# A change to a kernel

A Trainium2 kernel in raw Bass. Each change is traced through the code before it is run; then its result is given, and at the end why.

## The inputs

From the reference program:

~~~python
D_MODEL = 1024
BATCH = 1
SEQ = 512
DEPTH = 2
NORM_EPS = 1e-6
N_BUCKETS = 32
MAX_DISTANCE = 128
N_ATTN_HEADS = 8
SSM_HEADS = 8
SSM_HEAD_DIM = 64
SSM_D_INNER = SSM_HEADS * SSM_HEAD_DIM
SSM_GROUPS = 2
SSM_STATE = 128
SSM_CONV = 4
SSM_CHUNK = 128
SSM_CONV_CH = SSM_D_INNER + 2 * SSM_GROUPS * SSM_STATE
DSA_HEADS = N_ATTN_HEADS
DSA_HEAD_DIM = 64
IDX_HEADS = 4
IDX_DIM = 64
DSA_TOPK = 256
DSA_Q_BLOCK = 128
EVEN_SPLITS = (SSM_D_INNER, SSM_CONV_CH, SSM_HEADS, DSA_HEADS * DSA_HEAD_DIM, DSA_HEAD_DIM, DSA_HEAD_DIM, IDX_HEADS * IDX_DIM, IDX_DIM, IDX_HEADS)
EVEN_COLS = sum(EVEN_SPLITS)
EVEN_MIX = SSM_D_INNER + DSA_HEADS * DSA_HEAD_DIM
NSA_HEADS = N_ATTN_HEADS
NSA_KV_GROUPS = 2
NSA_HEAD_DIM = 128
NSA_KV_DIM = NSA_KV_GROUPS * NSA_HEAD_DIM
CMP_BLOCK = 32
CMP_STRIDE = 16
SEL_BLOCK = 64
SEL_TOPN = 16
WINDOW = 512
NSA_Q_BLOCK = 32
ODD_SPLITS = (NSA_HEADS * NSA_HEAD_DIM,) + (NSA_KV_DIM,) * 6 + (3 * NSA_HEADS,)
ODD_COLS = sum(ODD_SPLITS)
~~~

The reference program's inputs, by name, type and shape:

~~~text
x: float32 [1, 512, 1024]
rel_bias: float32 [32, 8]
attn_norm: float32 [2, 1024]
ffn_norm: float32 [2, 1024]
even_w_in: float32 [1, 1024, 2508]
even_conv_w: float32 [1, 4, 1024]
even_conv_b: float32 [1, 1024]
even_dt_bias: float32 [1, 8]
even_a_log: float32 [1, 8]
even_d_skip: float32 [1, 8]
even_ssm_norm: float32 [1, 512]
even_q_norm: float32 [1, 64]
even_k_norm: float32 [1, 64]
even_w_out: float32 [1, 1024, 1024]
odd_w_in: float32 [1, 1024, 2584]
odd_q_norm: float32 [1, 128]
odd_kc_norm: float32 [1, 128]
odd_ks_norm: float32 [1, 128]
odd_kw_norm: float32 [1, 128]
odd_cmp_pos_k: float32 [1, 32, 128]
odd_cmp_pos_v: float32 [1, 32, 128]
odd_cmp_k_w1: float32 [1, 4096, 128]
odd_cmp_k_w2: float32 [1, 128, 128]
odd_cmp_v_w1: float32 [1, 4096, 128]
odd_cmp_v_w2: float32 [1, 128, 128]
odd_w_out: float32 [1, 1024, 1024]
moe_router_group: float32 [2, 1024, 4]
moe_router_expert: float32 [2, 4, 1024, 8]
moe_w_gate: float32 [2, 32, 1024, 512]
moe_w_up: float32 [2, 32, 1024, 512]
moe_w_down: float32 [2, 32, 512, 1024]
~~~

## The kernel

This version passes the check below. Parts that the changes do not touch are left out, as marked.

~~~python
from contextlib import ExitStack, contextmanager
import numpy as np
import concourse.bass as bass
from concourse import mybir
F32 = mybir.dt.float32
BF16 = mybir.dt.bfloat16
I32 = mybir.dt.int32
ALU = mybir.AluOpType
ACT = mybir.ActivationFunctionType
AX = mybir.AxisListType
P = 128
SEQ, DM = 512, 1024
NT = SEQ // P
KD = DM // P
EPS = 1e-6
NEG = -1e30
CLAMP = 1e20
TAKEN = -3e38
NB, HEADS = 32, 8
BIAS_W = 2 * SEQ
TW = SEQ + P * (NT - 1)
SH, SD, SN, SG = 8, 64, 128, 2
DI = SH * SD
XBC = DI + 2 * SG * SN
CT = XBC // P
TAPS = 4
HD = 64
IH, ID = 4, 64
TOPK = min(256, SEQ // 4)
# ... lines 30 to 37 left out
O_DT, O_K, O_V = IH, IH + SH, IH + SH + HD
TOK = O_V + HD
EVEN_COLS = C_IW + IH
OG, OD = 2, 128
HPG = HEADS // OG
CB, CS = 32, 16
NC = (SEQ - CB) // CS + 1
# ... lines 45 to 49 left out
MG, EPG = 4, 8
# ... lines 51 to 53 left out
CAP = 64
# ... lines 55 to 66 left out
O_HT = O_X + NT * DM
O_ROWS = O_HT + KD * SEQ
# ... lines 69 to 85 left out
class Chain:
# ... lines 87 to 98 left out
    def enter(self, i, per_trip):
        self.term, self.start, self.per = i * per_trip, self.n, per_trip
    def leave(self, trips):
        assert self.n - self.start == self.per, (self.n - self.start, self.per)
        self.n, self.term = self.start + trips * self.per, None
COUNTS_ON = {
# ... lines 105 to 115 stand in the diff
    "m_cnt": ("ix_mm", 12), "m_routed": ("selm", 3),
}
def past(name):
# ... lines 119 to 122 left out
    def sb(self, name, shape, dt=F32):
        return self.ctx.enter_context(self.nc.sbuf_tensor(name, shape, dt))
# ... lines 125 to 131 left out
def split(ap, *dims):
    names = "abcd"[:len(dims)]
    return ap.rearrange(f"p ({' '.join(names)}) -> p {' '.join(names)}", **dict(zip(names, dims)))
def build(nc, ins, out):
    ctx = ExitStack()
    with ctx:
        ctx.enter_context(nc.allow_non_contiguous_dma(reason="small parameters, channels onto partitions"))
        env = Env(nc, ctx)
        sb, S = env.sb, env.s
        dram = lambda name, shape: nc.dram_tensor(name, shape, F32, kind="Internal").ap()
        arena = sb("arena", [P, ARENA])
        bank = [ctx.enter_context(nc.psum_tensor(f"bank{n}", [P, 512], F32)) for n in range(8)]
        def at(off, *dims):
            n = int(np.prod(dims))
            return split(arena[:, off:off + n], *dims) if len(dims) > 1 else arena[:, off:off + n]
        bias_row_d = dram("bias_row_d", [HEADS, BIAS_W])
        y_d = [dram(f"y_d{n}", [2 * NA, 512]) for n in range(2)]
        ident = sb("ident", [P, P])
        identb = sb("identb", [P, P], BF16)
        ones = sb("ones", [P, P])
        tri = sb("tri", [P, P])
# ... lines 153 to 179 left out
        hT = at(O_HT, KD, SEQ)
# ... lines 181 to 206 left out
        def turn_pe(pe, tag, src, ready, then=None):
# ... lines 208 to 222 left out
        def turn_evac(eng, tag, dst, i, half):
# ... lines 224 to 226 left out
            ins_ = nc.vector.tensor_copy(d, b) if half else nc.scalar.activation(d, b, ACT.Copy)
# ... lines 228 to 231 left out
        TILE_PAIRS = ((0, NT - 1), tuple(range(1, NT - 1)))
        TILES = [i for pair in TILE_PAIRS for i in pair]
        score_bank = [bank[0], bank[1], bank[6], bank[7]]
        class Attention:
# ... lines 236 to 266 left out
                eng.wait_ge(self.sem(f"copied_{u['copy']}"), u["copied"])
# ... lines 268 to 277 left out
                    if "src" in u and u["tile"] == i:
# ... lines 279 to 290 left out
            def turn(self, pe, u):
# ... lines 292 to 294 left out
                if "m" in u:
                    pe.wait_ge(self.sem("ex"), u["a"] + 1)
                    for kt, w in self.tiles(u):
                        mm = nc.tensor.transpose(b[0:w, kt * P:(kt + 1) * P],
# ... lines 299 to 304 stand in the diff
            def values(self, pe, u):
                self.copied(pe, u)
                if u["b"] == 0:
# ... lines 308 to 326 left out
            def copy_out(self, eng, u):
# ... lines 328 to 336 left out
                ins_ = nc.scalar.activation(d, s_, ACT.Copy) if u["copy"] == "act" else nc.vector.tensor_copy(d, s_)
                ins_.then_inc(self.sem(f"copied_{u['copy']}"), 1)
# ... lines 339 to 350 left out
            def dve(self, dve, link):
                N = len(self.seq)
                for t in range(N + 5):
                    if t < N and "m" in self.seq[t]:
# ... lines 355 to 359 left out
                        ins_ = nc.vector.tensor_tensor_reduce(
                            out=self.p[:, u["a"] % 4, 0:L], in0=score_bank[u["a"] % 4][:, 0:L], in1=u["bias"],
                            scale=-1.0, scalar=3e38, op0=ALU.add, op1=ALU.min, accum_out=negm)
                        if u.get("clamp"):
                            link(ins_)
                            ins_ = nc.vector.tensor_scalar(negm, negm, CLAMP, None, ALU.min)
# ... lines 366 to 480 left out
        def mix_turn_out(eng, nt, i, half):
# ... lines 482 to 484 left out
            ins_ = nc.vector.tensor_copy(d, b) if half else nc.scalar.activation(d, b, ACT.Copy)
# ... lines 486 to 500 left out
        T = at(e0, HEADS, TW); e0 += HEADS * TW
        xbcT = at(e0, CT, SEQ + TAPS - 1)
        xtok = at(e0, NT, DI)
        btok = at(e0 + NT * DI, NT, SG * SN)
        state = at(e0 + NT * (DI + SG * SN), DI)
        y_t = at(e0 + NT * (DI + SG * SN) + DI, DI)
        e0 += CT * (SEQ + TAPS - 1)
        O_XBCS = e0
        xbcS = at(e0, CT, SEQ); e0 += CT * SEQ
        z = at(e0, NT, DI); e0 += NT * DI
        O_QROWS = e0
        qrows = at(e0, NT, HEADS * HD); e0 += NT * HEADS * HD
        eqT = at(e0, 4, SEQ); e0 += 4 * SEQ
        k2 = at(e0, SEQ); e0 += 2 * SEQ
        kvd = at(e0, NT, TOK); e0 += NT * TOK
        selm = split(arena[:, e0:e0 + NT * SEQ // 2].bitcast(BF16), NT, SEQ); e0 += NT * SEQ // 2
        O_SCORE = e0
        score = at(e0, NT - 1, SEQ); e0 += (NT - 1) * SEQ
        iqT = at(e0, 2, SEQ); ik2 = at(e0 + 2 * SEQ, SEQ); e0 += 4 * SEQ
        O_EW = e0
# ... lines 521 to 533 stand in the diff
        yjunk = at(O_SS + 3584, DI)
        e_wo = [hT, at(2 * EW + KD * 512, KD, 512)]
        relu = at(O_ROWS, 4, SEQ)
        rows_m = at(O_ROWS, 2, NT, DI)
        mixT = at(2 * EW, KD, SEQ)
        table = at(O_QROWS, BIAS_W)
        brow = at(O_QROWS + BIAS_W, BIAS_W)
        relb = sb("relb", [NB + 1, HEADS])
        conv_w = sb("conv_w", [P, TAPS, CT])
        conv_b = sb("conv_b", [P, CT])
        dt_bias = sb("dt_bias", [P, SH]); a_log = sb("a_log", [P, SH]); d_skip = sb("d_skip", [P, SH])
        head_gain = sb("head_gain", [P, 2])
# ... lines 546 to 552 stand in the diff
        EV_CHUNKS = [[(C_IQ, EVEN_COLS - C_IQ)], [(C_XBC, 512)], [(C_XBC + 512, 512)], [(C_Z, DI)], [(C_Q, HEADS * HD)]]
        W_TOK = IH * ID + ID
        J_IQ, J_IK, J_KV, J_XBC, J_Z, J_Q, J_END = 0, 2, 3, 5, 13, 17, 21
        CHUNK_JOBS = [J_XBC, J_XBC + 4, J_Z, J_Q, J_END]
        SC = [(i, h) for i in range(1, NT) for h in range(IH)]
        def load_chunk(sp, c, chunks, src, bufs, tag, done_jobs):
# ... lines 559 to 562 left out
            for c0, n in chunks[c]:
                sp.dma_start(bufs[c % nbuf][:, :, off:off + n],
                             src[:, c0:c0 + n].rearrange("(k p) c -> p k c", p=P)).then_inc(S(f"{tag}_w{c}"), 16)
                off += n
        def even_sp(sp):
# ... lines 568 to 579 left out
            for k in range(TAPS):
                sp.dma_start(conv_w[:, k, :],
                             ins["even_conv_w"][0, k].rearrange("(c p) -> p c", p=P)).then_inc(S("par_in"), 16)
            for t_, name in ((dt_bias, "even_dt_bias"), (a_log, "even_a_log"), (d_skip, "even_d_skip")):
                sp.dma_start(t_[:], bcast_rows(ins[name][0], SH)).then_inc(S("par_in"), 16)
            for n, name in enumerate(("even_q_norm", "even_k_norm")):
                for half in range(2):
                    sp.dma_start(head_gain[half * HD:(half + 1) * HD, n:n + 1],
                                 ins[name][0].rearrange("(p c) -> p c", c=1)).then_inc(S("par_in"), 16)
            sp.wait_ge(S("brow"), 2)
            sp.dma_start(bias_row_d, brow[0:HEADS, :]).then_inc(S("bias_out"), 16)
            sp.wait_ge(S("bias_out"), 16)
            load_bias(sp, "T_in0")
            for c in range(2, 5):
                load_chunk(sp, c, EV_CHUNKS, w_in, ew, "ep", CHUNK_JOBS)
            sp.wait_ge(S("ep_mm"), J_Q)
            sp.dma_start(ssm_gain, bcast_rows(ins["even_ssm_norm"][0], DI)).then_inc(S("ssm_gain_in"), 16)
            sp.wait_ge(S("ep_mm"), J_END)
            sp.dma_start(e_wo[0], ins["even_w_out"][0, :, 0:512].rearrange("(k p) c -> p k c", p=P)).then_inc(S("eo_w0"), 16)
            sp.wait_ge(S("ssm_row"), NT)
            sp.wait_ge(S("qk_turned"), 1)
            sp.dma_start(e_wo[1], ins["even_w_out"][0, :, 512:1024].rearrange("(k p) c -> p k c", p=P)).then_inc(S("eo_w1"), 16)
        def load_bias(sp, done):
            src = bass.AP(bias_row_d.tensor, 0, [[1, P], [BIAS_W, HEADS], [1, TW]])
            sp.dma_start(T, src).then_inc(S(done), 16)
        def even_pe(pe):
# ... lines 606 to 608 left out
            def job(n, mms):
                if n >= 4:
                    pe.wait_ge(S("ep_ev"), n - 3)
                for mm_args in mms:
                    for k in range(KD):
                        o, l, r = mm_args(k)
                        mm = nc.tensor.matmul(o, l, r, start=(k == 0), stop=(k == KD - 1))
                mm.then_inc(S("ep_mm"), 1)
            def channels(n, w, c0, hTk=hT):
                b = bank[n % 4]
                job(n, [lambda k: (b[:, :], w[:, k, c0:c0 + P], hT[:, k, :])])
            def tokens(n, w, tiles, cols):
                b = bank[n % 4]
                job(n, [lambda k, i=i, s=s: (b[:, s * cols:(s + 1) * cols], hT[:, k, i * P:(i + 1) * P], w[:, k, 0:cols])
                        for s, i in enumerate(tiles)])
# ... lines 624 to 640 left out
            for j in range(2):
                b2 = bank[(J_KV + j) % 4]
                job(J_KV + j, [lambda k, i=2 * j + t_, t_=t_: (b2[:, t_ * TOK:(t_ + 1) * TOK], hT[:, k, i * P:(i + 1) * P],
                                                              ew[0][:, k, W_TOK:W_TOK + TOK]) for t_ in range(2)])
            def index_scores(i):
                if i == 1:
                    pe.wait_ge(S("ep_ev"), J_IK + 1)
                    pe.wait_ge(S("brow"), 2)
                for h in range(IH):
                    u = (i - 1) * IH + h
                    if u >= 4:
                        pe.wait_ge(S("ix_relu"), u - 3)
                    L, r = (i + 1) * P, slice((h % 2) * ID, (h % 2 + 1) * ID)
                    nc.tensor.matmul(bank[4 + u % 4][:, 0:L], iqT[r, h // 2, i * P:(i + 1) * P], ik2[r, 0:L],
                                     start=True, stop=True).then_inc(S("ix_mm"), 1)
            for c in range(2):
                pe.wait_ge(S(f"ep_w{1 + c}"), 16)
                for j in range(4):
# ... lines 659 to 751 stand in the diff
                turn_evac(act, "n0", hT, i, 0)
            for half in range(2):
                act.wait_ge(S("bias_mm"), half + 1)
                nc.scalar.activation(brow[0:HEADS, half * 512:(half + 1) * 512], bank[4 + half][0:HEADS, :],
                                     ACT.Copy).then_inc(S("brow"), 1)
            def ev(n, dst, src, scale=1.0):
                act.wait_ge(S("ep_mm"), n + 1)
                return nc.scalar.activation(dst, src, ACT.Copy)
            for j in range(2):
                ev(J_IQ + j, iqT[:, j, :], bank[J_IQ + j][:, :]).then_inc(S("ep_ev"), 1)
            ev(J_IK, ik2, bank[J_IK % 4][:, :]).then_inc(S("ep_ev"), 1)
            for j in range(2):
                n = J_KV + j
                ev(n, kvd[:, 2 * j:2 * j + 2, :], split(bank[n % 4][:, 0:2 * TOK], 2, TOK)).then_inc(S("ep_ev"), 1)
            turned(act, "n0")
            def score_relus(i):
                for h in range(IH):
# ... lines 769 to 772 left out
                    nc.scalar.activation(relu[:, u % 4, 0:L], bank[4 + u % 4][:, 0:L], ACT.Relu,
                                         scale=float(ID * IH) ** -0.5).then_inc(S("ix_relu"), 1)
            act.wait_ge(S("pads"), 1)
            for c in range(CT):
# ... lines 777 to 779 left out
                ev(n, xbcT[:, c, TAPS - 1:], bank[n % 4][:, :]).then_inc(S("ep_ev"), 1)
                if c == 0:
                    act.wait_ge(S("par_in"), 16 * 12)
                    act.wait_ge(S("bias_out"), 16)
                if c >= 2:
                    act.wait_ge(S("conv"), c - 1)
                act.wait_ge(S("ep_ev"), n + 1)
# ... lines 787 to 798 stand in the diff
                for c in range(2 * i, 2 * i + 2):
                    act.wait_ge(S("conv"), c + 1)
# ... lines 801 to 838 stand in the diff
            steps = 0
            def c(ins_):
                nonlocal steps
                steps += 1
                ins_.then_inc(S("pool_const"), 1)
            g_ = nc.gpsimd
            c(g_.memset(ident[:], 0.0)); c(g_.memset(ones[:], 1.0)); c(g_.memset(onesb[:], 1.0)); c(g_.memset(tri[:], 1.0))
# ... lines 846 to 869 left out
            pool.wait_ge(S("par_in"), 16 * 12)
            g_.tensor_scalar(head_gain[:, 0:1], head_gain[:, 0:1], HD ** -0.5, None, ALU.mult).then_inc(S("hgain"), 1)
            sums = 0
            for c in range(CT):
                pool.wait_ge(S("taps"), TAPS * (c + 1))
                for k in range(1, TAPS):
                    ins_ = g_.tensor_tensor(xbcS[:, c, :], xbcS[:, c, :], tap[c % 2][:, k - 1, :], ALU.add)
                    if k < TAPS - 1:
                        sums += 1
                        ins_.then_inc(S("tap_sum"), 1)
                        pool.wait_ge(S("tap_sum"), sums)
                ins_.then_inc(S("conv"), 1)
            def head_norm(n, sums):
                pool.wait_ge(S("ssq"), n + 1)
                g_.tensor_scalar(sums, sums, 1.0 / HD, EPS, ALU.mult, ALU.add).then_inc(S("ssq_ms"), 1)
# ... lines 885 to 897 stand in the diff
        def even_dve(dve, link):
            v_ = nc.vector
            for i in range(NT):
# ... lines 901 to 906 stand in the diff
                sc = score[:, i - 1, 0:L]
# ... lines 908 to 1015 stand in the diff
        def flat(ap):
            return ap.rearrange("p a b -> p (a b)")
        def even_weigh(a, pool, u):
            return nc.gpsimd.tensor_tensor(a.coef[:, u["m"] % 4, :], a.sums[:, u["m"] % 4, :], minus1[:, 0:2], ALU.pow)
        def even_finish(a, dve, link, u):
            o = rows_m[:, 1, u["i"], u["j"] * 2 * HD:(u["j"] + 1) * 2 * HD]
            return nc.vector.tensor_tensor(split(o, 2, HD), split(bank[4 + u["m"] % 2][:, 0:2 * HD], 2, HD),
# ... lines 1023 to 1030 stand in the diff
                r = slice(q * HD, (q + 1) * HD)
                units.append(dict(L=L, D=HD, paired=True, q=eqT[r, j, i * P:(i + 1) * P], k=k2[r, 0:L], bias=tile_bias(2 * j + q, i),
                                  v=lambda kt: kvd[:, kt, O_V:O_V + HD], copy=("act", "dve")[q]))
                if i:
                    units[q]["mask"] = selm[:, i, 0:L]
            return units
# ... lines 1037 to 1045 stand in the diff
        oqT = at(o0, HEADS, SEQ); o0 += HEADS * SEQ
        O_KROWS = o0
        krows = at(o0, 2, NT, OKV); o0 += 2 * NT * OKV
# ... lines 1049 to 1054 left out
        blk = [at(o0 + q * OG * CB * NC, CB, OG * NC) for q in range(2)]
# ... lines 1056 to 1102 left out
        def odd_pe(pe):
# ... lines 1104 to 1112 left out
            def tokens(n, w, i, cols):
                job(n, [(bank[n % 4][:, 0:cols], lambda k: hT[:, k, i * P:(i + 1) * P], lambda k: w[:, k, 0:cols])])
# ... lines 1115 to 1280 left out
            def scale_queries(half):
                dve.wait_ge(S("oss_rstd"), past("oss_rstd") + 2 + half)
                for i in range(NT):
                    q_ = split(rows[:, i, half * 512:(half + 1) * 512], 4, OD)
                    v_.tensor_tensor(q_, q_, heads_bc(oss[:, i, 4 * half:4 * half + 4], OD), ALU.mult).then_inc(S("oq_n"), 1)
# ... lines 1286 to 1854 left out
~~~

## The check

Each version is built for the chip and then run in the instruction-level simulator with its race detector on. The run must end, and the outputs must be finite and agree with the reference within bounds. A version can fail by a data race, a semaphore race, a deadlock, NaN or inf, wrong values, a read of memory that it has not written, or a refusal by the build. The simulator fills memory that was never written with NaN and refuses most reads of bytes that still belong to an earlier tile. The race detector takes semaphore waits and drains, with what follows from them, as order. Queue order serves between TensorE's matmuls and transposes, except in the row-tile case below; on another engine it does not order a compute instruction's write after an earlier compute instruction's read, whatever the distance. It also counts as data races, when nothing orders them, two engines on one PSUM bank and 32-partition quadrant, reads included; two matmuls from different row tiles of one tiling mode into one bank and quadrant; and two Pool instructions in which different Q7 cores both read or both write the same 16 partitions, the cores being counted from each operand's start partition. A wait on an engine's compute instruction covers its earlier compute instructions. Most reads of SBUF or PSUM bytes last written under another tensor's name are refused, padding included.

## Change 1, to the kernel above

~~~diff
--- before.py
+++ after.py
@@ -105,11 +105,11 @@
     "T_in1": ("T_in0", 16), "opar_in": ("par_in", 192), "op_ev": ("ep_ev", 21), "op_mm": ("ep_mm", 21),
     "op_w0": ("ep_w0", 16), "op_w1": ("ep_w1", 16), "op_w2": ("ep_w2", 16), "op_w3": ("ep_w3", 16),
     "op_w4": ("ep_w4", 16), "op_w5": ("ep_wkv", 32), "oo_add": ("eo_add", 8), "oo_mm": ("eo_mm", 8),
-    "oo_w0": ("eo_w0", 16), "oo_w1": ("eo_w1", 16), "blk": ("seg", 8), "c_hid": ("cb_mm", 4),
-    "c_rows": ("abc_mm", 8), "cw1_in0": ("table_in", 32), "cw1_in1": ("ssm_gain_in", 16), "gl_exp": ("eac", 1),
+    "oo_w0": ("eo_w0", 16), "oo_w1": ("eo_w1", 16), "blk": ("cbm", 4), "c_hid": ("cb_mm", 4),
+    "c_rows": ("abc_mm", 8), "cw1_in0": ("table_in", 32), "cw1_in1": ("ssm_gain_in", 16), "gl_exp": ("eac", 3),
     "hid_c": ("decay", 8), "kcT": ("z_silu", 4), "kc_ms": ("y_ms", 4), "kc_n": ("dA", 1), "kc_raw": ("a_exp", 1),
     "kc_rstd": ("y_rstd", 4), "kc_ss": ("acum", 1), "kc_turned": ("acum_mm", 1), "ok_n": ("mt", 8),
-    "ok_out": ("tok_out", 8), "ok_turned": ("tok_turned", 8), "oq_n": ("qn", 4), "oq_out": ("qk_out", 5),
+    "ok_out": ("tok_out", 6), "ok_turned": ("tok_turned", 6), "oq_n": ("qn", 4), "oq_out": ("qk_out", 5),
     "oq_turned": ("qk_turned", 5), "oss": ("ssq", 5), "oss_ms": ("ssq_ms", 5), "oss_rstd": ("ssq_rstd", 5),
     "qscale": ("hgain", 1),
     "m_rw": ("bias_out", 16), "m_rmm": ("bias_mm", 2), "m_oh": ("conv", 8),
@@ -299,6 +299,8 @@
                                                  self.p[:, u["a"] % 4, kt * P:kt * P + w], ident[:])
                 else:
                     self.finished(pe, u["needs"])
+                    if u["ready"]:
+                        pe.wait_ge(*u["ready"])
                     for k in range(4):
                         mm = nc.tensor.transpose(b[:, k * P:(k + 1) * P], u["src"][:, k * P:(k + 1) * P], ident[:])
                 mm.then_inc(self.sem("tr"), 1)
@@ -521,13 +523,13 @@
         ew = [at(e0, KD, 512), at(e0 + KD * 512, KD, 512)]
         assert e0 + 2 * KD * 512 + SEQ <= RING * EW, e0
         O_SS = O_EW + KD * 512
-        seg = at(O_SS, SG, 4, P)
+        seg = [at(O_SS, SG, 4, P), at(O_SCORE + (NT - 1) * SEQ, SG, 4, P)]
         cbm = at(O_SS + 1024, SG, P)
         xdt = at(O_SS + 1280, DI)
         xw = at(O_SS + 1792, DI)
         y2 = at(O_SS + 2304, DI)
         ssm_gain = at(O_SS + 2816, DI)
-        krn = at(O_SS + 3328, NT, P)
+        krn = at(O_SCORE + (NT - 1) * SEQ + 1024, NT, P)
         junk = at(O_ROWS + NT * DI, NT, DI)
         kjunk = at(O_SS + 3328, NT, HD)
         tap = [at(O_ROWS + NT * DI, TAPS - 1, SEQ), at(O_QROWS, TAPS - 1, SEQ)]
@@ -546,7 +548,7 @@
         m8 = sb("m8", [P, 8])
         dt = sb("dt", [P, NT, SH]); dt_e = sb("dt_e", [P, NT, SH]); dA = sb("dA", [P, NT, SH])
         acum = sb("acum", [P, NT, SH]); eac = sb("eac", [P, NT, SH])
-        alast = sb("alast", [P, SH]); cdecay = sb("cdecay", [P, SH]); to_end = sb("to_end", [P, SH])
+        alast = sb("alast", [P, NT, SH]); cdecay = sb("cdecay", [P, NT, SH]); to_end = sb("to_end", [P, NT, SH])
         ssq = sb("ssq", [P, NT, HEADS + 1])
         ssg = sb("ssg", [P, 2])
         w_in = ins["even_w_in"][0]
@@ -659,93 +661,117 @@
                     if c == 0 and j < NT - 1:
                         index_scores(j + 1)
                     channels(J_XBC + 4 * c + j, ew[(1 + c) % 2], j * P)
-            pe.wait_ge(S("ep_w3"), 16)
-            for i in range(NT):
-                tokens(J_Z + i, ew[1], (i,), DI)
-            pe.wait_ge(S("ep_ev"), J_Q)
-            pe.wait_ge(S("dA"), 1)
-            for i in range(NT):
-                mm = nc.tensor.matmul(bank[3][:, i * SH:(i + 1) * SH], tri[:], dA[:, i, :], start=True, stop=True)
-            mm.then_inc(S("acum_mm"), 1)
-            pe.wait_ge(S("silu"), CT)
-            def ssm_first(i):
-                sl = slice(i * P, (i + 1) * P)
-                if i >= 1:
-                    pe.wait_ge(S("seg"), 2 * i)
-                    pe.wait_ge(S("cbm"), i)
+            def decays(i):
+                pe.wait_ge(S("seg"), 2 * i)
                 for g in range(SG):
                     for h in range(4):
                         mm = nc.tensor.matmul(bank[6 + g][:, h * P:(h + 1) * P],
                                               dA[:, i, 4 * g + h:4 * g + h + 1].broadcast_to((P, P)), tri[:],
                                               start=True, stop=True)
                     mm.then_inc(S("abc_mm"), 1)
-                if i == 0:
-                    pe.wait_ge(S("acum"), 1)
+            def products(i):
+                if i >= 1:
+                    pe.wait_ge(S("cbm"), i)
                 for g in range(SG):
-                    mm = nc.tensor.matmul(bank[3][:, g * P:(g + 1) * P], xbcS[:, 4 + g, sl], xbcS[:, 6 + g, sl],
-                                          start=True, stop=True)
+                    mm = nc.tensor.matmul(bank[3][:, g * P:(g + 1) * P], xbcS[:, 4 + g, i * P:(i + 1) * P],
+                                          xbcS[:, 6 + g, i * P:(i + 1) * P], start=True, stop=True)
                 mm.then_inc(S("cb_mm"), 1)
+            def queries(i):
+                b = q_bank(i)
+                if i in (0, 1):
+                    pe.wait_ge(S("tok_out"), (2, 4)[i])
+                else:
+                    pe.wait_ge(*((S("tok_out"), 5) if i == 2 else (S("sq"), 3)))
+                for k in range(KD):
+                    mm = nc.tensor.matmul(b[:, :], hT[:, k, i * P:(i + 1) * P], ew[0][:, k, :],
+                                          start=(k == 0), stop=(k == KD - 1))
+                mm.then_inc(S("ep_mm"), 1)
+            pe.wait_ge(S("dA"), 1)
+            pe.wait_ge(S("ix_relu"), len(SC))
+            for n, t_ in enumerate((tri, ones)):
+                mm = nc.tensor.matmul(bank[4][:, n * NT * SH:(n + 1) * NT * SH], t_[:], dA[:].rearrange("p i h -> p (i h)"),
+                                      start=True, stop=True)
+            mm.then_inc(S("acum_mm"), 1)
+            decays(0)
+            pe.wait_ge(S("ep_w3"), 16)
+            for i in range(NT):
+                tokens(J_Z + i, ew[1], (i,), DI)
+            pe.wait_ge(S("ep_ev"), J_Q)
+            pe.wait_ge(S("silu"), CT)
+            pe.wait_ge(S("acum"), 1)
+            for i in range(NT):
+                for j in range(4):
+                    mm = nc.tensor.transpose(x_bank[i][:, j * P:(j + 1) * P], xbcS[:, j, i * P:(i + 1) * P], ident[:])
+                mm.then_inc(S("tok_turned"), 1)
+            for pair in range(2):
+                if pair:
+                    products(0)
+                    pe.wait_ge(S("tok_out"), 1)
+                for i in range(2):
+                    for g in range(SG):
+                        mm = nc.tensor.transpose(b_bank[pair][:, (2 * i + g) * P:(2 * i + g + 1) * P],
+                                                 xbcS[:, 4 + g, (2 * pair + i) * P:(2 * pair + i + 1) * P], ident[:])
+                mm.then_inc(S("tok_turned"), 1)
+            pe.wait_ge(S("ep_w4"), 16)
+            queries(0)
+            for i in range(NT):
+                if i < NT - 1:
+                    queries(i + 1)
                 if i >= 1:
                     pe.wait_ge(S("state"), i)
+                    pe.wait_ge(S("sq"), 2)
                     for g in range(SG):
-                        mm = nc.tensor.matmul(bank[1][:, g * 256:(g + 1) * 256], xbcS[:, 6 + g, sl],
+                        mm = nc.tensor.matmul(bank[1][:, g * 256:(g + 1) * 256], xbcS[:, 6 + g, i * P:(i + 1) * P],
                                               state[:, g * 256:(g + 1) * 256], start=True, stop=True)
                     mm.then_inc(S("yoff_mm"), 1)
-            def ssm_second(i):
                 if i < NT - 1:
                     pe.wait_ge(S("xw"), i + 1)
+                    pe.wait_ge(S("tok_out"), 6)
                     for g in range(SG):
                         mm = nc.tensor.matmul(bank[2][:, g * 256:(g + 1) * 256], btok[:, i, g * P:(g + 1) * P],
                                               xw[:, g * 256:(g + 1) * 256], start=True, stop=True)
                     mm.then_inc(S("st_mm"), 1)
+                    decays(i + 1)
+                    products(i + 1)
                 for g in range(SG):
                     pe.wait_ge(S("mt"), 2 * i + g + 1)
                     for h in range(4):
                         hh = 4 * g + h
-                        mm = nc.tensor.matmul(bank[0][:, hh * SD:(hh + 1) * SD], seg[:, g, h, :],
+                        mm = nc.tensor.matmul(bank[0][:, hh * SD:(hh + 1) * SD], seg[i % 2][:, g, h, :],
                                               xdt[:, hh * SD:(hh + 1) * SD], start=True, stop=True)
                 mm.then_inc(S("yd_mm"), 1)
-            ssm_first(0)
-            for i in range(NT):
+                if i == 1:
+                    pe.wait_ge(S("kn"), 2)
+                    for t_ in range(NT):
+                        mm = nc.tensor.transpose(turn_bank[0][:, t_ * P:(t_ + 1) * P], krn[:, t_, :], ident[:])
+                    mm.then_inc(S("qk_turned"), 1)
                 if i >= 1:
-                    pe.wait_ge(S("tok_out"), 2 * i)
-                for j in range(4):
-                    mm = nc.tensor.transpose(bank[4][:, j * P:(j + 1) * P], xbcS[:, j, i * P:(i + 1) * P], ident[:])
-                mm.then_inc(S("tok_turned"), 1)
-                for g in range(SG):
-                    mm = nc.tensor.transpose(bank[5][:, g * P:(g + 1) * P], xbcS[:, 4 + g, i * P:(i + 1) * P], ident[:])
-                mm.then_inc(S("tok_turned"), 1)
-            pe.wait_ge(S("ep_w4"), 16)
-            for i in range(NT):
-                if i >= 1:
-                    ssm_first(i)
-                if i == 0:
-                    pe.wait_ge(S("tok_out"), 2 * NT)
-                if i >= 2:
-                    pe.wait_ge(S("sq"), i)
-                for k in range(KD):
-                    mm = nc.tensor.matmul(bank[4 + i % 2][:, :], hT[:, k, i * P:(i + 1) * P], ew[0][:, k, :],
-                                          start=(k == 0), stop=(k == KD - 1))
-                mm.then_inc(S("ep_mm"), 1)
-                ssm_second(i)
-            pe.wait_ge(S("y_gated"), NT)
-            pe.wait_ge(S("kn"), 2)
-            for i in range(NT):
-                mm = nc.tensor.transpose(bank[0][:, i * P:(i + 1) * P], krn[:, i, :], ident[:])
-            mm.then_inc(S("qk_turned"), 1)
-            for i in range(NT):
-                pe.wait_ge(S("qn"), i + 1)
-                if i >= 2:
-                    pe.wait_ge(S("qk_out"), i)
-                for j in range(4):
-                    mm = nc.tensor.transpose(bank[1 + i % 2][:, j * P:(j + 1) * P], qrows[:, i, j * P:(j + 1) * P], ident[:])
-                mm.then_inc(S("qk_turned"), 1)
+                    turn_queries(pe, i - 1)
+            turn_queries(pe, NT - 1)
             pe.wait_ge(S("qk_out"), NT + 1)
             pe.wait_ge(S("T_in0"), 16)
             pe.wait_ge(S("selm"), NT - 1)
-            pe.wait_ge(S("ssm_row"), NT)
             even_att.pe(pe)
             outproj_pe(pe, even_att, "eo", mixT, e_wo, 0)
+        x_bank = [bank[0], bank[1], bank[2], bank[4]]
+        b_bank = [bank[5], bank[0]]
+        turn_bank = [bank[2], bank[5]]
+        def q_bank(i):
+            return (bank[1], bank[4], bank[5], bank[4])[i]
+        def turn_queries(pe, i):
+            pe.wait_ge(S("qn"), i + 1)
+            pe.wait_ge(S("qk_out"), i)
+            if i == 0:
+                pe.wait_ge(S("sq"), 4)
+            for j in range(4):
+                mm = nc.tensor.transpose(turn_bank[1 - i % 2][:, j * P:(j + 1) * P], qrows[:, i, j * P:(j + 1) * P], ident[:])
+            mm.then_inc(S("qk_turned"), 1)
+        def softplus(act):
+            act.wait_ge(S("dt_abs"), 1)
+            nc.scalar.activation(dt_e[:], dt_e[:], ACT.Exp, scale=-1.0).then_inc(S("dt_exp"), 1)
+            nc.scalar.activation(a_log[:], a_log[:], ACT.Exp).then_inc(S("a_exp"), 1)
+            act.wait_ge(S("dt_exp"), 1)
+            nc.scalar.activation(dt_e[:], dt_e[:], ACT.Ln, bias=1.0).then_inc(S("dt_ln"), 1)
         def even_act(act):
             norm_act(act, "n0", lambda e, i: e.wait_ge(S("x_in"), 16 * NT))
             for i in range(NT):
@@ -787,12 +813,8 @@
                 for k in range(TAPS):
                     nc.scalar.activation(tap[c % 2][:, k - 1, :] if k else xbcS[:, c, :], xbcT[:, c, k:k + SEQ], ACT.Copy,
                                          scale=conv_w[:, k, c:c + 1]).then_inc(S("taps"), 1)
-            def softplus():
-                act.wait_ge(S("dt_abs"), 1)
-                nc.scalar.activation(dt_e[:], dt_e[:], ACT.Exp, scale=-1.0).then_inc(S("dt_exp"), 1)
-                nc.scalar.activation(a_log[:], a_log[:], ACT.Exp).then_inc(S("a_exp"), 1)
-                act.wait_ge(S("dt_exp"), 1)
-                nc.scalar.activation(dt_e[:], dt_e[:], ACT.Ln, bias=1.0).then_inc(S("dt_ln"), 1)
+                if c == CT // 2:
+                    softplus(act)
             for i in range(NT):
                 n = J_Z + i
                 ev(n, z[:, i, :], bank[n % 4][:, :]).then_inc(S("ep_ev"), 1)
@@ -801,38 +823,56 @@
                     nc.scalar.activation(xbcS[:, c, :], xbcS[:, c, :], ACT.Silu, bias=conv_b[:, c:c + 1]).then_inc(S("silu"), 1)
                 act.wait_ge(S("ep_ev"), n + 1)
                 nc.scalar.activation(z[:, i, :], z[:, i, :], ACT.Silu).then_inc(S("z_silu"), 1)
-                if i == 1:
-                    softplus()
-            for i in range(NT):
-                act.wait_ge(S("tok_turned"), 2 * i + 1)
-                nc.scalar.activation(xtok[:, i, :], bank[4][:, :], ACT.Copy).then_inc(S("tok_out"), 1)
-                act.wait_ge(S("tok_turned"), 2 * i + 2)
-                nc.scalar.activation(btok[:, i, :], bank[5][:, 0:SG * SN], ACT.Copy).then_inc(S("tok_out"), 1)
+            act.wait_ge(S("acum"), 1)
+            nc.scalar.activation(eac[:], acum[:], ACT.Exp).then_inc(S("eac"), 1)
+            nc.scalar.activation(cdecay[:], alast[:], ACT.Exp).then_inc(S("eac"), 1)
+            nc.scalar.activation(to_end[:], to_end[:], ACT.Exp).then_inc(S("eac"), 1)
+            for i in range(NT):
+                act.wait_ge(S("tok_turned"), i + 1)
+                nc.scalar.activation(xtok[:, i, :], x_bank[i][:, :], ACT.Copy).then_inc(S("tok_out"), 1)
+            for pair in range(2):
+                act.wait_ge(S("tok_turned"), NT + pair + 1)
+                nc.scalar.activation(btok[:, 2 * pair:2 * pair + 2, :], split(b_bank[pair][:, :], 2, SG * SN), ACT.Copy).then_inc(S("tok_out"), 1)
             act.wait_ge(S("ep_ev"), J_Q)
             nc.scalar.activation(kjunk, kvd[:, :, O_K:O_K + HD], ACT.Square).then_inc(S("sq"), 1)
-            act.wait_ge(S("acum"), 1)
-            nc.scalar.activation(eac[:], acum[:], ACT.Exp).then_inc(S("eac"), 1)
-            for i in range(NT):
-                act.wait_ge(S("alast"), i + 1)
-                nc.scalar.activation(to_end[:], to_end[:], ACT.Exp).then_inc(S("ends"), 1)
-                nc.scalar.activation(cdecay[:], alast[:], ACT.Exp).then_inc(S("ends"), 1)
+            def decays(i):
+                if i >= 2:
+                    act.wait_ge(S("yd_mm"), i - 1)
                 for g in range(SG):
+                    act.wait_ge(S("abc_mm"), 2 * i + g + 1)
+                    for h in range(4):
+                        hh = 4 * g + h
+                        ins_ = nc.scalar.activation(seg[i % 2][:, g, h, :], bank[6 + g][:, h * P:(h + 1) * P], ACT.Relu,
+                                                    bias=acum[:, i, hh:hh + 1], scale=-1.0)
+                    ins_.then_inc(S("seg"), 1)
                     act.wait_ge(S("seg"), 2 * i + g + 1)
-                    nc.scalar.activation(seg[:, g], seg[:, g], ACT.Exp).then_inc(S("decay"), 1)
+                    nc.scalar.activation(seg[i % 2][:, g], seg[i % 2][:, g], ACT.Exp, scale=-1.0).then_inc(S("decay"), 1)
+            def queries(i):
                 act.wait_ge(S("ep_mm"), J_Q + i + 1)
-                nc.scalar.activation(qrows[:, i, :], bank[4 + i % 2][:, :], ACT.Copy).then_inc(S("ep_ev"), 1)
-                nc.scalar.activation(junk[:, i, :], bank[4 + i % 2][:, :], ACT.Square).then_inc(S("sq"), 1)
+                nc.scalar.activation(qrows[:, i, :], q_bank(i)[:, :], ACT.Copy).then_inc(S("ep_ev"), 1)
+                nc.scalar.activation(junk[:, i, :], q_bank(i)[:, :], ACT.Square).then_inc(S("sq"), 1)
+            def turned_queries(i):
+                act.wait_ge(S("qk_turned"), i + 2)
+                nc.scalar.activation(eqT[:, :, i * P:(i + 1) * P], split(turn_bank[1 - i % 2][:, :], 4, P), ACT.Copy,
+                                     scale=head_gain[:, 0:1]).then_inc(S("qk_out"), 1)
+            decays(0)
+            queries(0)
+            for i in range(NT):
+                if i < NT - 1:
+                    queries(i + 1)
+                    decays(i + 1)
+                if i >= 2:
+                    turned_queries(i - 2)
                 act.wait_ge(S("y_gated"), i + 1)
                 for g in range(SG):
                     nc.scalar.activation(yjunk[:, g * 256:(g + 1) * 256], y_t[:, g * 256:(g + 1) * 256], ACT.Square,
                                          accum_out=ssg[:, g:g + 1]).then_inc(S("y_sq"), 1)
-            act.wait_ge(S("qk_turned"), 1)
-            act.wait_ge(S("hgain"), 1)
-            nc.scalar.activation(k2, bank[0][:, :], ACT.Copy, scale=head_gain[:, 1:2]).then_inc(S("qk_out"), 1)
-            for i in range(NT):
-                act.wait_ge(S("qk_turned"), i + 2)
-                nc.scalar.activation(eqT[:, :, i * P:(i + 1) * P], split(bank[1 + i % 2][:, :], 4, P), ACT.Copy,
-                                     scale=head_gain[:, 0:1]).then_inc(S("qk_out"), 1)
+                if i == 1:
+                    act.wait_ge(S("qk_turned"), 1)
+                    act.wait_ge(S("hgain"), 1)
+                    nc.scalar.activation(k2, turn_bank[0][:, :], ACT.Copy, scale=head_gain[:, 1:2]).then_inc(S("qk_out"), 1)
+            for i in range(2, NT):
+                turned_queries(i)
             even_att.act(act)
             outproj_act(act, "eo", 0)
         def even_pool(pool):
@@ -885,13 +925,13 @@
                 pool.wait_ge(S("ssq_ms"), n + 1)
                 half = split(nhalf[:, 0:sums.shape[1] * sums.shape[2]], sums.shape[1], sums.shape[2])
                 g_.tensor_tensor(sums, sums, half, ALU.pow).then_inc(S("ssq_rstd"), 1)
-            for i in range(NT):
+            head_norm(0, ssq[:, :, HEADS:])
+            for i in range(NT):
+                head_norm(i + 1, ssq[:, i:i + 1, 0:HEADS])
                 pool.wait_ge(S("y_sq"), 2 * i + 2)
                 g_.tensor_scalar(ssg[:], ssg[:], 1.0 / (DI // SG), EPS, ALU.mult, ALU.add).then_inc(S("y_ms"), 1)
                 pool.wait_ge(S("y_ms"), i + 1)
                 g_.tensor_tensor(ssg[:], ssg[:], nhalf[:, 0:2], ALU.pow).then_inc(S("y_rstd"), 1)
-                head_norm(i, ssq[:, i - 1:i, 0:HEADS] if i else ssq[:, :, HEADS:])
-            head_norm(NT, ssq[:, NT - 1:NT, 0:HEADS])
             even_att.pool(pool)
         def heads_bc(ap, w):
             return ap.unsqueeze(2).broadcast_to((P, ap.shape[1], w))
@@ -901,6 +941,10 @@
                 norm_row(dve, "n0", i)
             norm_turns(dve, "n0")
             dve.wait_ge(S("ep_ev"), J_KV + 2)
+            dve.wait_ge(S("par_in"), 16 * 12)
+            link(v_.tensor_tensor(dt[:], kvd[:, :, O_DT:O_DT + SH], dt_bias[:].unsqueeze(1).broadcast_to((P, NT, SH)), ALU.add))
+            link(v_.tensor_scalar(dt_e[:], dt[:], -1.0, None, ALU.mult))
+            v_.tensor_tensor(dt_e[:], dt_e[:], dt[:], ALU.max).then_inc(S("dt_abs"), 1)
             for u, (i, h) in enumerate(SC):
                 L = (i + 1) * P
                 dve.wait_ge(S("ix_relu"), u + 1)
@@ -908,108 +952,95 @@
                 v_.scalar_tensor_tensor(sc, relu[:, u % 4, 0:L], kvd[:, i, h:h + 1],
                                         score_base[:, SEQ - L:] if h == 0 else sc, ALU.mult, ALU.add).then_inc(S("ix_acc"), 1)
                 dve.wait_ge(S("ix_acc"), u + 1)
-            def take(sc, n):
-                with dve.Fori(0, n // 16) as r:
-                    link.enter(r, 4)
-                    for _ in range(2):
-                        link(v_.max(m8[:], sc))
-                        link(v_.match_replace(sc, m8[:], sc, TAKEN))
-                    link.leave(n // 16)
-            def raw_dt():
-                dve.wait_ge(S("ep_ev"), J_Z)
-                dve.wait_ge(S("par_in"), 16 * 12)
-                link(v_.tensor_tensor(dt[:], kvd[:, :, O_DT:O_DT + SH], dt_bias[:].unsqueeze(1).broadcast_to((P, NT, SH)), ALU.add))
-                link(v_.tensor_scalar(dt_e[:], dt[:], -1.0, None, ALU.mult))
-                v_.tensor_tensor(dt_e[:], dt_e[:], dt[:], ALU.max).then_inc(S("dt_abs"), 1)
-            for i in range(1, NT):
+            def take(i):
                 L = (i + 1) * P
                 sc = score[:, i - 1, 0:L]
-                take(sc, TOPK // 2)
-                if i == NT - 1:
-                    raw_dt()
-                take(sc, TOPK - TOPK // 2)
+                for _ in range(TOPK // 8):
+                    link(v_.max(m8[:], sc))
+                    link(v_.match_replace(sc, m8[:], sc, TAKEN))
                 v_.tensor_scalar(selm[:, i, 0:L], sc, TAKEN / 2, NEG, ALU.is_gt, ALU.mult).then_inc(S("selm"), 1)
+            take(1)
+            dve.wait_ge(S("dt_ln"), 1)
+            link(v_.scalar_tensor_tensor(dt[:], dt[:], 0.0, dt_e[:], ALU.max, ALU.add))
+            dve.wait_ge(S("a_exp"), 1)
+            v_.scalar_tensor_tensor(dA[:], dt[:], -1.0, a_log[:].unsqueeze(1).broadcast_to((P, NT, SH)),
+                                    ALU.mult, ALU.mult).then_inc(S("dA"), 1)
+            take(2)
+            dve.wait_ge(S("acum_mm"), 1)
+            sums = split(bank[4][:, 0:2 * NT * SH], 2, NT, SH)
+            link(v_.tensor_copy(acum[:], sums[:, 0]))
+            link(v_.tensor_copy(alast[:], sums[:, 1]))
+            v_.tensor_tensor(to_end[:], alast[:], acum[:], ALU.subtract).then_inc(S("acum"), 1)
+            take(3)
             def key_sums():
                 dve.wait_ge(S("sq"), 1)
                 v_.tensor_reduce(ssq[:, :, HEADS:HEADS + 1], kjunk, AX.X, ALU.add).then_inc(S("ssq"), 1)
             def query_sums(i):
                 dve.wait_ge(S("sq"), i + 2)
                 v_.tensor_reduce(ssq[:, i, 0:HEADS], split(junk[:, i, :], HEADS, HD), AX.X, ALU.add).then_inc(S("ssq"), 1)
-            dve.wait_ge(S("dt_ln"), 1)
-            link(v_.scalar_tensor_tensor(dt[:], dt[:], 0.0, dt_e[:], ALU.max, ALU.add))
-            dve.wait_ge(S("a_exp"), 1)
-            v_.scalar_tensor_tensor(dA[:], dt[:], -1.0, a_log[:].unsqueeze(1).broadcast_to((P, NT, SH)),
-                                    ALU.mult, ALU.mult).then_inc(S("dA"), 1)
-            dve.wait_ge(S("acum_mm"), 1)
-            v_.tensor_copy(acum[:], split(bank[3][:, 0:NT * SH], NT, SH)).then_inc(S("acum"), 1)
-            dve.wait_ge(S("acum"), 1)
+            def scale_keys():
+                dve.wait_ge(S("ssq_rstd"), 1)
+                for q in range(2):
+                    v_.tensor_tensor(krn[:, :, q * HD:(q + 1) * HD], kvd[:, :, O_K:O_K + HD],
+                                     ssq[:, :, HEADS:HEADS + 1].broadcast_to((P, NT, HD)), ALU.mult).then_inc(S("kn"), 1)
+            def scale_queries(i):
+                dve.wait_ge(S("ssq_rstd"), i + 2)
+                q_ = split(qrows[:, i, :], HEADS, HD)
+                v_.tensor_tensor(q_, q_, heads_bc(ssq[:, i, 0:HEADS], HD), ALU.mult).then_inc(S("qn"), 1)
+            def ssm_row(i):
+                dve.wait_ge(S("y_rstd"), i + 1)
+                for g in range(SG):
+                    cs = slice(g * 256, (g + 1) * 256)
+                    ins_ = v_.scalar_tensor_tensor(rows_m[:, 0, i, cs], y_t[:, cs], ssg[:, g:g + 1], ssm_gain[:, cs],
+                                                   ALU.mult, ALU.mult)
+                ins_.then_inc(S("ssm_row"), 1)
+            def per_head(ap):
+                return split(ap, SH, SD)
+            dve.wait_ge(S("eac"), 3)
+            link(v_.tensor_tensor(to_end[:], to_end[:], dt[:], ALU.mult))
             dve.wait_ge(S("ssm_gain_in"), 16)
             dve.wait_ge(S("ep_mm"), J_Q)
             for i in range(NT):
-                for g in range(SG):
-                    dve.wait_ge(S("abc_mm"), 2 * i + g + 1)
-                    link(v_.tensor_copy(alast[:, 4 * g:4 * g + 4], split(bank[6 + g][:, :], 4, P)[:, :, P - 1]))
-                v_.tensor_tensor(to_end[:], alast[:], acum[:, i, :], ALU.subtract).then_inc(S("alast"), 1)
-                if i >= 1:
-                    dve.wait_ge(S("yd_mm"), i)
-                for g in range(SG):
-                    for h in range(4):
-                        hh = 4 * g + h
-                        ins_ = v_.tensor_scalar(seg[:, g, h, :], bank[6 + g][:, h * P:(h + 1) * P],
-                                                acum[:, i, hh:hh + 1], 0.0, ALU.subtract, ALU.min)
-                    ins_.then_inc(S("seg"), 1)
                 dve.wait_ge(S("cb_mm"), i + 1)
                 v_.tensor_tensor(cbm, split(bank[3][:, 0:SG * P], SG, P), tri[:].unsqueeze(1).broadcast_to((P, SG, P)),
                                  ALU.mult).then_inc(S("cbm"), 1)
-                dve.wait_ge(S("tok_out"), 2 * i + 1)
-                link(v_.tensor_tensor(split(xdt, SH, SD), split(xtok[:, i, :], SH, SD), heads_bc(dt[:, i, :], SD), ALU.mult))
-                dve.wait_ge(S("ends"), 2 * i + 2)
+                dve.wait_ge(S("tok_out"), i + 1)
+                link(v_.tensor_tensor(per_head(xdt), per_head(xtok[:, i, :]), heads_bc(dt[:, i, :], SD), ALU.mult))
                 if i < NT - 1:
-                    if i >= 1:
-                        dve.wait_ge(S("st_mm"), i)
-                    v_.tensor_tensor(split(xw, SH, SD), split(xdt, SH, SD), heads_bc(to_end[:], SD), ALU.mult).then_inc(S("xw"), 1)
+                    v_.tensor_tensor(per_head(xw), per_head(xtok[:, i, :]), heads_bc(to_end[:, i, :], SD), ALU.mult).then_inc(S("xw"), 1)
+                dve.wait_ge(S("cbm"), i + 1)
                 for g in range(SG):
                     dve.wait_ge(S("decay"), 2 * i + g + 1)
-                    dve.wait_ge(S("cbm"), i + 1)
-                    v_.tensor_tensor(seg[:, g], seg[:, g], cbm[:, g:g + 1, :].broadcast_to((P, 4, P)), ALU.mult).then_inc(S("mt"), 1)
-                link(v_.tensor_tensor(split(y2, SH, SD), split(xtok[:, i, :], SH, SD), heads_bc(d_skip[:], SD), ALU.mult))
+                    sg_ = seg[i % 2][:, g]
+                    v_.tensor_tensor(sg_, sg_, cbm[:, g:g + 1, :].broadcast_to((P, 4, P)), ALU.mult).then_inc(S("mt"), 1)
                 if i >= 1:
-                    dve.wait_ge(S("eac"), 1)
+                    ssm_row(i - 1)
+                link(v_.tensor_tensor(per_head(y2), per_head(xtok[:, i, :]), heads_bc(d_skip[:], SD), ALU.mult))
+                if i >= 1:
                     dve.wait_ge(S("yoff_mm"), i)
                     dve.wait_ge(S("ssm_row"), i)
-                    link(v_.tensor_tensor(split(y_t, SH, SD), split(bank[1][:, :], SH, SD), heads_bc(eac[:, i, :], SD), ALU.mult))
+                    link(v_.tensor_tensor(per_head(y_t), per_head(bank[1][:, :]), heads_bc(eac[:, i, :], SD), ALU.mult))
                     link(v_.tensor_tensor(y2, y2, y_t, ALU.add))
                 if i < NT - 1:
                     dve.wait_ge(S("st_mm"), i + 1)
                     if i == 0:
                         v_.tensor_copy(state, bank[2][:, :]).then_inc(S("state"), 1)
                     else:
-                        link(v_.tensor_tensor(split(state, SH, SD), split(state, SH, SD), heads_bc(cdecay[:], SD), ALU.mult))
+                        link(v_.tensor_tensor(per_head(state), per_head(state), heads_bc(cdecay[:, i, :], SD), ALU.mult))
                         v_.tensor_tensor(state, state, bank[2][:, :], ALU.add).then_inc(S("state"), 1)
                 if i == 0:
                     key_sums()
-                else:
-                    query_sums(i - 1)
+                query_sums(i)
+                if i == 1:
+                    scale_keys()
+                if i >= 1:
+                    scale_queries(i - 1)
                 dve.wait_ge(S("z_silu"), i + 1)
-                dve.wait_ge(S("eac"), 1)
                 dve.wait_ge(S("yd_mm"), i + 1)
                 link(v_.tensor_tensor(y2, y2, bank[0][:, :], ALU.add))
                 v_.tensor_tensor(y_t, y2, z[:, i, :], ALU.mult).then_inc(S("y_gated"), 1)
-                dve.wait_ge(S("y_rstd"), i + 1)
-                for g in range(SG):
-                    cs = slice(g * 256, (g + 1) * 256)
-                    ins_ = v_.scalar_tensor_tensor(rows_m[:, 0, i, cs], y_t[:, cs], ssg[:, g:g + 1], ssm_gain[:, cs],
-                                                   ALU.mult, ALU.mult)
-                ins_.then_inc(S("ssm_row"), 1)
-            query_sums(NT - 1)
-            dve.wait_ge(S("ssq_rstd"), 1)
-            for q in range(2):
-                v_.tensor_tensor(krn[:, :, q * HD:(q + 1) * HD], kvd[:, :, O_K:O_K + HD],
-                                 ssq[:, :, HEADS:HEADS + 1].broadcast_to((P, NT, HD)), ALU.mult).then_inc(S("kn"), 1)
-            for i in range(NT):
-                dve.wait_ge(S("ssq_rstd"), i + 2)
-                q_ = split(qrows[:, i, :], HEADS, HD)
-                v_.tensor_tensor(q_, q_, heads_bc(ssq[:, i, 0:HEADS], HD), ALU.mult).then_inc(S("qn"), 1)
+            scale_queries(NT - 1)
+            ssm_row(NT - 1)
             dve.wait_ge(S("T_in0"), 16)
             even_att.dve(dve, link)
             outproj_dve(dve, "eo", 0)
@@ -1023,8 +1054,9 @@
                                            a.coef[:, u["m"] % 4, :].unsqueeze(2).broadcast_to((P, 2, HD)), ALU.mult)
         def tile_bias(h, i):
             return T[:, h, ::-1][:, SEQ - P - i * P:SEQ]
-        def mix_turn(tile, half, src, dst, needs, copy):
-            return dict(tile=tile, src=src, dst=dst[:, 4 * half:4 * half + 4, tile * P:(tile + 1) * P], needs=needs, copy=copy)
+        def mix_turn(tile, half, src, dst, needs, copy, ready=None):
+            return dict(tile=tile, src=src, dst=dst[:, 4 * half:4 * half + 4, tile * P:(tile + 1) * P], needs=needs, copy=copy,
+                        ready=ready)
         def even_branches(i, j):
             L, units = (i + 1) * P, []
             for q in range(2):
@@ -1037,9 +1069,9 @@
         E_ORDER = [(i, j) for pair in TILE_PAIRS for j in range(HEADS // 2) for i in pair]
         def even_turn(i, half):
             return mix_turn(i, half, rows_m[:, half, i, :], mixT, len(E_ORDER) // 2 * (1 if i in TILE_PAIRS[0] else 2) - 1 if half else -1,
-                            ("act", "dve")[i % 2])
+                            ("act", "dve")[i % 2], None if half else (S("ssm_row"), NT))
         even_att = Attention("ea", E_ORDER, even_branches,
-                             {-1: [even_turn(i, 0) for i in range(NT)], 10: [even_turn(TILES[0], 1)], 11: [even_turn(TILES[1], 1)],
+                             {**{2 + i: [even_turn(i, 0)] for i in range(NT)}, 10: [even_turn(TILES[0], 1)], 11: [even_turn(TILES[1], 1)],
                               "tail": [even_turn(i, 1) for i in TILES[2:]]},
                              2 * EW + 2 * KD * 512, even_weigh, even_finish)
         o0 = HEADS * TW
~~~

### Trace

1. Hunks in order.
 - COUNTS_ON: new totals for `blk` (now on `cbm`), `gl_exp`, `ok_out` and `ok_turned`.
 - `Attention.turn`: an optional `ready` wait.
 - Buffers: `seg` doubled, with seg[1] over `iqT`; `krn` over `ik2`; `alast`, `cdecay` and `to_end` per chunk.
 - `even_pe`: reordered, with new bank maps `x_bank`, `b_bank`, `turn_bank` and `q_bank`.
 - `even_act`: `softplus` moved, `decays` now reads PSUM by Relu, queries and turns interleaved.
 - `even_pool`: head norms reordered.
 - `even_dve`: `dt` earlier, `take` unrolled, norms inside the chunk loop.
 - `mix_turn`/`even_turn`: `ready` on `ssm_row`, turns keyed 2 to 5 in place of -1.

2. Counts. `tok_out` rises by 4 in the x loop and 2 in the pair loop, giving 6; `tok_turned` is likewise 6. `eac` gets three increments. `abc_mm` gets two per `decays(i)` over i=0..3, so 8. `seg` is 8 but now comes from ACT, and `blk` moved to `cbm`, which DVE raises 4 times. `qk_turned` and `qk_out` are 1+4 = 5. `ssq` is 1+4 = 5. The table agrees.

3. Overlaps of moved buffers. seg[1] starts at O_SCORE+1536, where `iqT` holds 1024 words; `krn` starts 1024 further, on `ik2`. Are index matmuls finished by then? ACT's relus wait on the score matmuls, DVE consumes all 12, and `pe.wait_ge(S("ix_relu"), len(SC))` precedes `decays(0)`. seg[1] is first written at `decays(1)`, after `abc_mm` 3. `krn` is written by DVE after its own `ix_relu` waits. Both hold. seg[0] lies on ew[1]; ACT writes it only after evacuating every z job, so ew[1] has been read.

4. Early arithmetic. DVE raises `dt_abs` before the scores, after `ep_ev` J_KV+2 and `par_in`. ACT runs `softplus` at c==4, and DVE waits `dt_ln` and `a_exp` before dA. PE waits dA, writes 64 columns of bank 4 and raises `acum_mm`. DVE splits those as 2×4×8, and the increment on the `to_end` subtract covers both copies. The ones product gives the chunk total, which is the old last column. Relu(acum − x) followed by Exp at scale −1 equals exp(min(x − acum, 0)). The arithmetic holds.

5. Token transposes. z jobs 13..16 use banks 1, 2, 3, 0; `pe.wait_ge(S("ep_ev"), J_Q)` frees them, and `acum` frees bank 4. Transposes go to 0, 1, 2, 4, then bank 5. Bank 0 is reused for the second pair after `tok_out` 1. Query banks: 1 after `tok_out` 2, 4 after 4, 5 after 5, 4 again after `sq` 3 (key square plus two query squares). These close.

6. Deadlock at the first trip. PE i=0 needs `xw` 1, then issues `decays(1)` with `seg` 2 from ACT's `decays(0)`, then `products(1)` with `cbm` 1, then waits `mt`. ACT waits `abc_mm` 3 and 4 before `y_gated` 1; PE issues those before the `mt` wait. DVE reaches `y_gated` 1 after `yd_mm` 1. Pool takes `ssq` 1, `ssq` 2, then `y_sq` 2, in the order DVE and ACT provide them. No cycle here.

7. Bank 1 and bank 0 in the middle. `yoff_mm` at i=1 waits `sq` 2, so query 0 has left bank 1; at i=2 it waits `state` 2, raised after DVE's bank 1 read. Bank 0 at i=1 is rewritten after `mt` 3, which DVE issues after its bank 0 add of trip 0. Ordered.

8. Bank 2. Trip i=0 writes it for `st_mm` after `tok_out` 6, which covers `x_bank[2]`. At i=1, after `yd_mm`, PE waits `kn` 2 and transposes keys into `turn_bank[0]`, which is bank 2. DVE's read of bank 2 for state 2 precedes `scale_keys`, so that write is safe. ACT reads it later: `nc.scalar.activation(k2, turn_bank[0][:, :], ...)`, raising `qk_out` 1. Who next writes bank 2? PE at i=2 does, since i < NT-1: `nc.tensor.matmul(bank[2][:, g * 256:(g + 1) * 256], btok[:, i, ...`. Does any wait before it cover ACT's k2 read?

9. PE's waits between the key transposes and that matmul:
 - `turn_queries(pe, 0)` waits `qn` 1, `qk_out` 0 (empty) and `sq` 4, which ACT raises in `queries(2)`, before k2.
 - `queries(3)` waits `sq` 3.
 - Then `state` 2, `sq` 2, `xw` 3 and `tok_out` 6.

 `xw` 3 comes from DVE at i=2, after `cb_mm` 3, `tok_out` 3 and its end of trip 1 (`yd_mm` 2). DVE's `ssm_row(1)`, with `y_rstd` 2, stands after `xw`, and even that covers only ACT's squares, which precede k2. None implies `qk_out` 1.

 On ACT, k2 stands after `decays(2)`, `y_gated` 2 and two squares. DVE goes straight from `y_gated` 2 to `cbm` and `xw` 3, while ACT performs the squares. So PE may overwrite bank 2 before or during the read. The first PE wait for `qk_out` 1 is `turn_queries(pe, 1)`, after this matmul. The Trainium skill's page on PSUM says a TensorE write against a ScalarE read in one bank and quadrant raises a collision and must be guarded by semaphore. All 128 partitions are involved. This is an unordered pair.

10. Remaining places. For bank 5, `turn_queries(0)` writes after `sq` 4, and `turn_queries(2)` waits `qk_out` 2. `turn_queries(1)` on bank 2 waits `qn` 2, which follows DVE's state 3 read. The e_wo[1] load waits `ssm_row` 4, after the last seg[0] reads. PE's `ssm_row` wait now sits with the turns, and DVE's `ssm_row(3)` follows the last `qn`. Whether the attention's `p` overlaps `ssm_gain` depends on lines left out, so it is not decided here.

11. Weighing. Builder totals, operand forms and waits show no earlier stop. The unordered pair of step 9 exists on every schedule, since no semaphore chain links k2's read to the i=2 state matmul. If the overwrite won in time, k2 would also be wrong, but the race detector should report first. The forecast is a data race on PSUM bank 2 between ACT's k2 copy and PE's `st_mm` matmul of trip 2.

Verdict before the run: it fails with a data race (chance of passing: 4 in 100).

### Result

The version failed with a data race.

~~~text
PsumBankConflict: PSUM bank conflict (core 0): PE WRITE(bank2) and the earlier Activation READ(bank2) both use PSUM bank 2, partitions 0-31, and nothing orders them: the earlier instruction is Activation instruction #137 and engine PE is only synchronized with Activation instructions through #124.
Prior Instruction I-4610 : ACT Activation wait:S[hgain]>=1 out=[dt.float32@arena_set+21528:[[49152, 128], [1, 512]]] in=[dt.float32@bank2_set:[[512, 128], [1, 512]], 0, dt.float32@head_gain_set+1:[[2, 128], [1, 1]], 0] func=ActivationFunctionType.Copy  update:S[qk_out]++1
Current Instruction I-855 :  PE Matmult wait:S[tok_out]>=6 out=[dt.float32@bank2_set:[[512, 128], [1, 256]]] in=[dt.float32@arena_set+33608:[[49152, 128], [1, 256]], dt.float32@arena_set+9728:[[49152, 128], [1, 128]]] start_tensor_calc=True stop_tensor_calc=True tile_size=(128, 128) tile_position=(0, 0) 
~~~

## Trying a fix

Steps 8 and 9 already found this fault. Activation instruction #137, I-4610, is the `k2` copy raising `qk_out`; I-855, `S[tok_out]>=6`, is the first state matmul of trip 2. PE knows Activation only through #124. The matmul needs a wait for `qk_out` 1; other printed bank reuses have theirs.

~~~diff
--- before.py
+++ after.py
@@ -727,4 +727,6 @@
                 if i < NT - 1:
                     pe.wait_ge(S("xw"), i + 1)
+                    if i >= 2:
+                        pe.wait_ge(S("qk_out"), 1)
                     pe.wait_ge(S("tok_out"), 6)
                     for g in range(SG):
~~~

The wait puts the trip 2 state matmul after the `k2` read. ACT reaches that read after `decays(2)`, `y_gated` 2 and `qk_turned` 1, all fed by work PE issues in trip 1, so no cycle closes. No increment is added and no total or buffer changes. The main risk is a fault hidden behind this one, likely in the attention lines left out, now that its turns come at keys 2 to 5. Chance of passing: 77 in 100.

The patched version failed with a data race.

~~~text
RaceCondition: Single-core race (core 0)
WRITE(arena) without proper synchronization with prior op READ(arena) which is DVE instruction #188, but this WRITE is only synchronized with DVE instructions through #187.
Prior Instruction I-7064 : DVE TensorScalarPtr wait:S[y_rstd]>=4 out=[dt.float32@arena_set+46592:[[49152, 128], [1, 256]]] in=[dt.float32@arena_set+10752:[[49152, 128], [1, 256]], dt.float32@ssg_set:[[2, 128], [1, 1]], dt.float32@arena_set+34632:[[49152, 128], [1, 256]]] op0=AluOpType.mult reverse0=False op1=AluOpType.mult reverse1=False apply_transpose=False is_tensor_scalar_addr=False is_scalar_tensor_tensor=True is_tensor_tensor_scan=False negate_second_output=False 
[cut]
~~~

### A second try, on top of the first

The bank 2 conflict is gone; a fault it hid now shows. The text is cut before the writer. I-7064, with `y_rstd` 4, is the first half of `ssm_row(3)`, reading `y_t` at 10752 and `ssm_gain` at 34632. DVE #187 is likely `scale_queries(3)`, which raises `qn` 4. The change moved PE's `ssm_row` wait from before `even_att.pe` to the turns at keys 2 to 5, so the first scores imply only `qn` 4. DVE's score wait then cannot cover #188, and queue order does not order its write after its read. The writer is likely the attention's `p`, placed from `2 * EW + 2 * KD * 512` across `ssm_gain`, as step 10 left open. DVE must wait for its last `ssm_row`; PE may still begin early.

~~~diff
--- before.py
+++ after.py
@@ -1045,4 +1045,5 @@
             ssm_row(NT - 1)
             dve.wait_ge(S("T_in0"), 16)
+            dve.wait_ge(S("ssm_row"), NT)
             even_att.dve(dve, link)
             outproj_dve(dve, "eo", 0)
~~~

DVE's own wait for `ssm_row` 4 puts both halves of `ssm_row(3)` before every attention write it makes. ACT's exponentials and copies likely follow DVE's first `p` write, and so are covered too. All four increments precede the wait on DVE, so it cannot deadlock, and no count moves. The risk is a writer on another engine that does not pass through DVE, or a later fault in left-out attention code. Chance of passing: 80 in 100.

The patched version passed the check.

The passing run confirms both waits; it was not run on a chip. The first puts the read before the overwrite. The second orders DVE's final reads before its attention writes. That `p` is the writer was a guess at left-out lines. "DVE must wait for its last `ssm_row`" is too strong: if the writer waits for PE's scores, PE's former wait before `even_att.pe` would serve too; that was not run. PE gives up overlapping trip 2's state product with the key copy.

## Why change 1 failed

The PSUM page's rule decides the first fault: two engines on one bank and quadrant need a semaphore. The old kernel turned the keys after `y_gated` NT, past all state products. On a chip an overlap raises the collision error and spoils the read, and an early write replaces the keys; how often is not run. If the writer is DVE itself, as was guessed, the check's queue-order rule decides the second, and whether a chip would meet that fault is not shown. PE's old `ssm_row` wait had covered it, and so had PE's `qn` waits: the old code raised `ssm_row` 4 before `qn` 1, and the change put `ssm_row(3)` after the last `qn`.

The trace in hindsight. The forecast was right, by the real cause. Step 9 decided it: listing PE's waits between the key transposes and trip 2's state matmul showed that none implies `qk_out` 1.

Recounted and correct: `sq` 4 as key plus queries 0, 1 and 2; `state` 2; `xw` 3; `abc_mm` 8; `tok_out` 6.

Step 10 came close to the second fault: it noted that PE's `ssm_row` wait had moved to the turns and that `ssm_row(3)` follows the last `qn`, but left the attention's `p` over `ssm_gain` undecided because of left-out lines. The second run reported an unordered read by `ssm_row(3)`, which reads `y_t` and `ssm_gain`; its printed part names neither the writer nor which of the two was overwritten. The patched version passed, with the `e_wo[1]` load as the change left it.

To carry over. When a PSUM result is moved earlier into a bank that a loop still writes, list the writer's waits up to its next write to that bank and check that one follows the other engine's read; a wait for that reader's earlier instruction does not cover it. When a wait is moved later, or an instruction is moved behind an increment that had covered it, check what else the old order had protected.
